# A change to a kernel

A Trainium2 kernel in Tile. Each change is traced through the code before it is run; then its result is given, and at the end why.

## The inputs

From the reference program:

~~~python
D_MODEL = 1024
BATCH = 1
SEQ = 1024
DEPTH = 1
ROPE_THETA = 10000.0
EPS = 1e-6
Q_BLOCK = 128
MLA_HEADS = 4
MLA_Q_RANK = 256
MLA_KV_RANK = 256
MLA_NOPE_DIM = 128
MLA_ROPE_DIM = 64
MLA_V_DIM = 128
DIFF_HEADS = 4
DIFF_QK_DIM = 64
DIFF_V_DIM = 2 * DIFF_QK_DIM
MIX_WIDTH = MLA_HEADS * MLA_V_DIM + DIFF_HEADS * DIFF_V_DIM
IN_SPLITS = (MLA_Q_RANK, MLA_KV_RANK, MLA_ROPE_DIM,
             DIFF_HEADS * 2 * DIFF_QK_DIM, DIFF_HEADS * 2 * DIFF_QK_DIM, DIFF_HEADS * DIFF_V_DIM)
IN_COLS = sum(IN_SPLITS)
N_GROUPS = 4
EXPERTS_PER_GROUP = 8
N_EXPERTS = N_GROUPS * EXPERTS_PER_GROUP
TOP_K = 2
D_EXPERT = 512
MOE_BLOCK = 128
CHUNK = 64
N_MIXERS = 2
CONV_WIDTH = 3
N_HEADS = 16
HEAD_DIM = D_MODEL // N_HEADS
LEFT_CHUNKS = 8
BAND = (LEFT_CHUNKS + 1) * CHUNK
MAX_REL_DIST = 256
N_REL = 2 * MAX_REL_DIST + 1
D_FF = (((8 * D_MODEL + 2) // 3 + 255) // 256) * 256
N_CONV_LAYERS = (DEPTH + N_MIXERS - 1) // N_MIXERS
N_ATTN_LAYERS = DEPTH // N_MIXERS
N_ADA = 6
def setup_inputs(seed=0):
    out = dict(first_inputs(seed))
    for name, value in second_inputs(seed + 1).items():
        if name != "x":
            out[name + "_2"] = value
    return out
def setup_inputs(seed=0):
    import zlib
    import numpy as np
    out = dict(_drawn_inputs(seed))
    spreads = {}
    factors = {'norm1_g': 8.0,
     'q_a_norm_g': 8.0,
     'w_q_up': 2.856,
     'kv_a_norm_g': 8.0,
     'lambda_q1': 8.0,
     'lambda_k1': 2.744,
     'lambda_q2': 200.0,
     'lambda_k2': 2.971,
     'subln_g': 8.0,
     'norm2_g': 4.373,
     'b_router_group': 8.0,
     'b_router_expert': 8.0,
     'norm_gains_2': 3.707}
    for name, (base, spread) in spreads.items():
        noise = np.random.default_rng([zlib.crc32(name.encode()), seed]).standard_normal(out[name].shape)
        drawn = base * np.exp(spread * noise) if base else spread * noise
        out[name] = __import__('jax').numpy.asarray(drawn.astype(out[name].dtype))
    for name, factor in factors.items():
        out[name] = (out[name] * factor).astype(out[name].dtype)
    return out
~~~

## The kernel

This version passes the check below. Parts that the changes do not touch are left out, as marked.

~~~python
import math
from contextlib import ExitStack
import numpy as np
import concourse.bass as bass
import concourse.tile as tile
from concourse import mybir
from concourse.masks import make_identity
from concourse._compat import with_exitstack
F32 = mybir.dt.float32
F32R = mybir.dt.float32r
BF16 = mybir.dt.bfloat16
I32 = mybir.dt.int32
U32 = mybir.dt.uint32
AF = mybir.ActivationFunctionType
OP = mybir.AluOpType
AX = mybir.AxisListType
PSUM = bass.MemoryType.PSUM
P = 128
S = 1024
D = 1024
NT = S // P
KD = D // P
EPS = 1e-6
MH = 4
DH = 4
NE = 32
DE = 512
CAP = 96
FF = 2816
# ... lines 30 to 35 left out
V_QG, V_KVG, V_SUB = 192, 194, 196
NV = 197
@with_exitstack
def block_kernel(ctx: ExitStack, tc: tile.TileContext, a, out, dbg=None, upto=99):
    nc = tc.nc
    pe, act, dve, pool, sp = nc.tensor, nc.scalar, nc.vector, nc.gpsimd, nc.sync
    def spool(name, bufs=1, st=None, **kw):
        return (st or ctx).enter_context(tc.tile_pool(name=name, bufs=bufs, reuse_waits="tile", **kw))
    const = spool("const")
# ... lines 45 to 50 left out
    def p2(name):
        return banks["pool"].tile([P, 1024], F32, name=name, tag="p2", bufs=banks["p2"])
# ... lines 53 to 58 left out
    def f32(t):
        return t.bitcast(F32)
# ... lines 61 to 70 left out
    iot = const.tile([P, P], F32, name="iot")
    fill = const.tile([P, 32], F32, name="fill")
    pool.memset(fill, 0.0)
    pool.iota(iot, pattern=[[1, P]], base=0, channel_multiplier=0, allow_small_or_imprecise_dtypes=True)
# ... lines 75 to 113 left out
        for hf in range(2):
# ... lines 115 to 118 left out
    def colv(name, n=8):
        return const.tile([P, n], F32, name=name)
# ... lines 121 to 141 left out
    def ada_finish(acc, which, h):
# ... lines 143 to 146 left out
        c0 = which * 48 + h * 4
# ... lines 148 to 158 left out
    x1_d = scratch("x1_d", S, D)
    h2_d = scratch("h2_d", S, D)
    ys_d = scratch("ys_d", NE * CAP + 1, D)
# ... lines 162 to 176 left out
        for hf in range(2):
# ... lines 178 to 183 left out
    def wload(src, shape, name="w", tag="wraw"):
        raw = wsp.tile(shape, F32, name=name + "raw", tag=tag)
        sp.dma_start(raw, src)
        return raw
    def wunit(src, shape, name="w", eng=None):
        return wsplit(wload(src, shape, name), name, eng)
    def wsplit(raw, name="w", eng=None):
        shape = list(raw.shape)
        hi = wsp.tile(shape, F32R, name=name + "hi", tag="whi")
        lo = wsp.tile(shape, F32R, name=name + "lo", tag="wlo")
        split(hi, lo, raw, eng)
        return hi, lo
# ... lines 196 to 206 left out
    sp.dma_start(lamv, bass.AP(tensor=a["lams"].tensor, offset=a["lams"].offset, ap=[[0, P], [64, 4], [1, 64]]))
# ... lines 208 to 223 left out
    for n_, k_, ty in (("whi", 3, F32R), ("wlo", 3, F32R)):
# ... lines 225 to 229 left out
        for c0, m in segs:
# ... lines 231 to 250 left out
        return pA.tile([P, S], dt, name=name, tag="hl", bufs=KD + 1)
# ... lines 252 to 278 left out
    def ada_sum(pms, acc, half):
# ... lines 280 to 288 left out
        hs = slice(half * 4, half * 4 + 4)
# ... lines 290 to 308 left out
    def h_feat(k):
        hlo[k] = h_slot("hlo", F32R)
        n_ = 2 if k % 4 == 0 else 1
# ... lines 312 to 358 left out
    def ct_chunk(t, pz, hi, lo):
        junk = pA.tile([P, 256], F32, name="cj", tag="rtmp", bufs=2)
# ... lines 361 to 387 left out
        for hf in range(2):
# ... lines 389 to 394 left out
        for hl in range(2):
# ... lines 396 to 411 left out
        for hl in range(2):
# ... lines 413 to 419 left out
    def kv_up(raw):
        kw = upsplit(raw, V_KVG)
# ... lines 422 to 479 left out
    for i, (kind, c) in enumerate(chunks):
# ... lines 481 to 496 left out
        for t in range(NT):
# ... lines 498 to 509 left out
            else:
                cx = pA.tile([P, 320], F32, name="cx", tag="cx", bufs=2)
                n_ = 320 if kind == "cq" else 256
# ... lines 513 to 521 left out
        for hl, st in enumerate((hi, lo)):
# ... lines 523 to 539 left out
    wsp = spool("wsp", 2, side="right")
    st_r = ctx.enter_context(ExitStack())
    pR = spool("pR", 4, st_r, side="right")
# ... lines 543 to 546 left out
    psum_phase(st2, p2=2, pa=2, pb=2)
    NB = 7
    def opt(name, src, pl=None, tag="op", bufs=NB):
# ... lines 550 to 554 left out
    def load_q(kind, h, qp, q=None):
        if q is None:
# ... lines 557 to 563 left out
    def scores(passes):
        ps = p2("ps")
        for hf in range(2):
            cs = slice(hf * 512, (hf + 1) * 512)
            for i, (l, r) in enumerate(passes):
                pe.matmul(ps[:, cs], lhsT=l, rhs=r[:, cs], start=(i == 0), stop=(i == len(passes) - 1))
        return ps
    def exps(ps, name, l):
        nm = small.tile([P, 1], F32, name="nmx", tag="nmx")
        dve.reduce_max(nm, ps, axis=AX.X, negate=True)
# ... lines 574 to 576 left out
    def pT_tiles():
        return [wsp.tile([P, NT, 256], F32R, name="pt" + tag, tag=tag) for tag in ("whi", "wraw")]
    pt0 = [pT_tiles()]
    class Pair:
# ... lines 581 to 584 left out
        def a(self, j):
            q, kk = self.q, sets[self.kind, self.h][0]
            js = slice(j * P, (j + 1) * P)
# ... lines 588 to 596 left out
            else:
                es, ls_ = [], []
                for m in range(2):
                    ps = scores([(q[:, 2 * m + i, js], kk[m]) for i in range(2)])
                    l = small.tile([P, 1], F32, name="l%d" % m, tag="l%d" % m)
                    es.append(exps(ps, "ed", l))
                    ls_.append(l)
# ... lines 604 to 615 left out
        def b(self, j):
            if j == 0:
                self.ph, self.pl = pt0.pop() if pt0 else pT_tiles()
            e = self.e[j]
            js = slice(j * P, (j + 1) * P)
            for hf in range(2):
# ... lines 622 to 626 left out
                ks = slice(hf * 4, hf * 4 + 4)
                split(self.ph[:, ks, js], self.pl[:, ks, js], ptv)
        def c(self):
            po = pa("po")
            vh, vl = (v.rearrange("p (t d) -> p t d", d=P) for v in sets[self.kind, self.h][1])
            for k in range(NT):
                mm3(po[:, 0:256], vh[:, k, :], vl[:, k, :], self.ph[:, k, :], self.pl[:, k, :], k == 0, k == NT - 1)
# ... lines 634 to 657 left out
            act.copy(rb, po[:, 256:512])
            dst = oT[self.qp][:, self.kind * MH + self.h, :]
            if self.kind == 0:
                dve.tensor_tensor(out=dst, in0=po[:, 0:256], in1=rb, op=OP.mult)
            else:
                dve.scalar_tensor_tensor(out=dst, in0=po[:, 0:256], scalar=g8, in1=rb, op0=OP.mult, op1=OP.mult)
# ... lines 664 to 669 left out
    def proj_load(wv, half, tag="wraw"):
        return [wload(wv[:, :, half * 512 + c * 256: half * 512 + (c + 1) * 256], [P, KD, 256], "wp", tag)
# ... lines 672 to 679 left out
    qq = wsp.tile([P, 2, 4, 256], F32R, name="qq", tag="wlo")
    k0 = opt("k0", dk_d[0], wsp, "wlo", 2)
# ... lines 682 to 689 left out
    oT = [pR.tile([P, MH + DH, 256], F32, name="oT", tag="rraw") for _ in range(4)]
    LAG = 2
    done = None
    for u in range(2 * n + LAG + 1):
# ... lines 694 to 700 left out
        if u == 2 * n - 8:
            g1row = pO.tile([P, D], F32, name="g1row")
            for hf in range(2):
# ... lines 704 to 707 left out
                act.copy(g1row[:, hf * 512:(hf + 1) * 512], pt)
# ... lines 709 to 713 left out
        if done is not None:
# ... lines 715 to 721 left out
    if dbg is not None and upto == 2:
        sp.dma_start(dbg["oT"].rearrange("h p s -> p h s"), oT)
        return
    st2.close()
    st_m = ctx.enter_context(ExitStack())
    PM = 5
    pM = spool("pM", PM, st_m)
    st3 = ctx.enter_context(ExitStack())
    pC = spool("pC", 1, st3)
    psum_phase(st3, pt=2, p2=2, pb=1, pc=1)
    def mod_row(pl, name, col):
        r = pl.tile([P, D], F32, name=name)
        bcast_row(r, col)
# ... lines 735 to 741 stand in the diff
    rank = const.tile([P, NT, 2], F32, name="rank")
    wgt = const.tile([P, NT, 2], F32, name="wgt")
    def o_split(t):
        oh = pC.tile([P, KD, P], F32R, name="oh", tag="oh", bufs=2)
        ol = pC.tile([P, KD, P], F32R, name="ol", tag="ol", bufs=2)
        split(oh, ol, oT[t // 2][:, :, t % 2 * P:(t % 2 + 1) * P])
        return oh, ol
    os_ = [o_split(0), o_split(1)]
    def wq(name, dt=F32):
        return pC.tile([P, 4, 256], dt, name=name, tag="wq", bufs=5)
    for c in (2, 3):
        wo_raw.append([wq("wqraw"), wq("wqraw")])
# ... lines 754 to 759 left out
    xr_ = {}
    def x_load(t):
        xr_[t] = pC.tile([P, D], F32, name="xr", tag="xr", bufs=3)
        sp.dma_start(xr_[t], a["x"][t * P:(t + 1) * P, :])
# ... lines 764 to 772 left out
    def wo_unit(c):
        if c < 3:
            tags = ("whi", "wraw") if c < 2 else ("wlo", "wlo")
            h8, l8 = (wsp.tile([P, KD, 256], F32R, name="wp", tag=tg) for tg in tags)
        hi, lo = [], []
        for q in range(2):
            ks = slice(q * 4, q * 4 + 4)
# ... lines 780 to 786 left out
        wo_u.append((hi, lo))
    def proj_mm(oh, ol, units, ps, c0=0):
        for c, (hi, lo) in enumerate(units):
            for k in range(KD):
                mm3(ps[:, (c0 + c) * 256:(c0 + c + 1) * 256], oh[:, k, :], ol[:, k, :], hi[k], lo[k],
# ... lines 792 to 796 left out
    def router_setup():
        pl = pc("sr")
        for k in range(KD):
            pe.matmul(pl[:, 0:40], lhsT=modv[:, 24 + k:25 + k].to_broadcast([P, P]), rhs=wr[:, k, :],
                      start=(k == 0), stop=(k == KD - 1))
        dve.tensor_tensor(out=br, in0=pl[:, 0:40], in1=br, op=OP.add)
        for k in range(KD):
            pool.tensor_scalar(wra[:, k, :], wr[:, k, :], ac2[:, k:k + 1], None, op0=OP.mult)
    def router(t, xT, r):
        pl = pc("lgt")
        for k in range(KD):
            pe.matmul(pl[:, 0:40], lhsT=xT[:, k, :], rhs=wra[:, k, :], start=(k == 0), stop=(k == KD - 1))
        sm = lambda n, sh, dt=F32: pC.tile([P] + sh, dt, name=n, tag=n, bufs=2)
        lg = sm("lg", [40])
        dve.scalar_tensor_tensor(out=lg, in0=pl[:, 0:40], scalar=r, in1=br, op0=OP.mult, op1=OP.add)
# ... lines 812 to 816 left out
        dve.tensor_scalar(pen, iot[:, 0:4], gi, -1e30, op0=OP.not_equal, op1=OP.mult)
# ... lines 818 to 824 left out
        dve.tensor_copy(eid[:, t, :], j8[:, 0:2])
        ohe, ohr = sm("ohe", [2, NE]), sm("ohr", [2, P])
        for k in range(2):
            dve.tensor_scalar(ohe[:, k, :], iot[:, 0:NE], eid[:, t, k:k + 1], None, op0=OP.is_equal)
        mb = sm("mb", [NE], BF16)
        dve.tensor_tensor(out=mb, in0=ohe[:, 0, :], in1=ohe[:, 1, :], op=OP.add)
        pr = pb("prk")
        pe.matmul(pr[:, 0:NE], lhsT=ltri, rhs=mb, start=True, stop=True)
        pe.matmul(pr[:, NE:2 * NE], lhsT=onesb, rhs=mb, start=True, stop=True)
        gx, ge, gs = sm("gx", [5]), sm("ge", [5]), sm("gs", [1])
        dve.tensor_tensor(out=gx[:, 4:5], in0=e8[:, 1:2], in1=e8[:, 0:1], op=OP.subtract)
        dve.tensor_scalar(gx[:, 0:4], lg[:, 0:4], m8[:, 0:1], None, op0=OP.subtract)
        act.activation(ge, gx, AF.Exp)
        rk = sm("rk", [NE])
        dve.tensor_tensor(out=rk, in0=pr[:, 0:NE], in1=cnt, op=OP.add)
        jk = sm("jk", [NE])
        for k in range(2):
            dve.scalar_tensor_tensor(out=jk, in0=rk, scalar=1.0, in1=ohe[:, k, :], op0=OP.mult, op1=OP.mult,
                                     accum_out=rank[:, t, k:k + 1])
            dve.tensor_scalar(ohr[:, k, :], iot, rank[:, t, k:k + 1], None, op0=OP.is_equal)
        dve.reduce_sum(gs, ge[:, 0:4], axis=AX.X)
# ... lines 846 to 848 left out
        ev = sm("ev", [2, 2, NE])
        for k in range(2):
            for i, v in enumerate((tokv[:, t:t + 1], wgt[:, t, k:k + 1])):
                dve.tensor_scalar(ev[:, k, i, :], ohe[:, k, :], v, None, op0=OP.mult)
        pt = pb("ptb")
        for k in range(2):
            pe.matmul(pt[:, 0:2 * NE], lhsT=ohr[:, k, :], rhs=ev[:, k].rearrange("p a b -> p (a b)"),
                      start=(k == 0), stop=(k == 1))
        dve.tensor_tensor(out=tbl, in0=tbl, in1=pt[:, 0:2 * NE].rearrange("p (a b) -> p a b", b=NE), op=OP.add)
        dve.tensor_tensor(out=cnt, in0=pr[:, NE:2 * NE], in1=cnt, op=OP.add)
    def x1_tile(t, pm):
        ts = slice(t * P, (t + 1) * P)
        x1 = xr_.pop(t)
        for hf in range(2):
            hs = slice(hf * 512, (hf + 1) * 512)
            dve.tensor_tensor(out=x1[:, hs], in0=pm[:, hs], in1=x1[:, hs], op=OP.add)
        if t + 2 < NT:
            x_load(t + 2)
        (act if t == NT - 1 else sp).dma_start(x1_d[ts, :], x1)
        xT = pC.tile([P, KD, P], F32, name="x1T", tag="x1T", bufs=1)
        for hf in range(2):
# ... lines 870 to 873 left out
            (dve.tensor_copy if hf else act.copy)(xT[:, hf * 4:hf * 4 + 4, :], pt.rearrange("p (k n) -> p k n", n=P))
# ... lines 875 to 881 left out
        (act if t == NT - 1 else sp).dma_start(h2_d[ts, :], h2)
    for c in range(2):
        wo_unit(c)
    pms = [p2("pm0"), p2("pm1")]
# ... lines 886 to 895 left out
    for t in range(2, NT):
        oo = o_split(t)
        pm = p2("pm")
        proj_mm(*oo, wo_u, pm)
        x1_tile(t, pm)
    idxg = const.tile([P, NE], I32, name="idxg")
    dve.tensor_scalar(idxg, tbl[:, 0], 4096.0, None, op0=OP.add)
    cmax = const.tile([P, 1], F32, name="cmax")
# ... lines 904 to 915 stand in the diff
        for nm, src in (("idxg", idxg), ("idxs", idxs), ("wsl", wsl), ("cnt", cnt), ("modv", modv)):
            sp.dma_start(dbg[nm], src)
        return
    st3.close()
    st_o.close()
    st4 = ctx.enter_context(ExitStack())
    pD = spool("pD", 2, st4)
    psum_phase(st4, p2=2, pa=2, pb=2)
    h2f = h2_d
    g_r = a["w_expert_gate"].rearrange("e (k p) f -> e p k f", p=P)
    u_r = a["w_expert_up"].rearrange("e (k p) f -> e p k f", p=P)
    d_r = a["w_expert_down"].rearrange("e (k p) f -> e p k f", p=P)
    XG = 3
    for n_, k_, ty in (("draw", 3, F32), ("whi", 1, F32R)):
        pD.tile([P, 4, DE], ty, name=n_, tag=n_, bufs=k_)
    xg = [pD.tile([P, D], F32, name=f"xg{i}", bufs=1) for i in range(XG)]
    for t_ in xg:
        pool.memset(t_, 0.0)
    HN = 3
    junkx = pD.tile([P, 1], F32, name="junkx", bufs=1)
    uc = [0]
# ... lines 937 to 943 stand in the diff
        uc[0] += 1
# ... lines 945 to 951 stand in the diff
        hi = (wsp if i % 3 < 2 else pD).tile(shape, F32R, name="mhi", tag="whi", bufs=2 if i % 3 < 2 else 1)
        for h in range(2 if i == NU - 1 else 1):
            m = slice(h * shape[1] // 2, (h + 1) * shape[1] // 2) if i == NU - 1 else slice(0, shape[1])
            act.copy(hi[:, m], raw[:, m])
        lo = wsp.tile(shape, F32R, name="mlo", tag="wlo")
        for h in range(2):
            m = slice(h * shape[1] // 2, (h + 1) * shape[1] // 2)
            eng = pool if i < 2 or i == NU - 1 else dve
            eng.tensor_tensor(out=lo[:, m], in0=raw[:, m], in1=f32(hi[:, m]), op=OP.subtract)
        return hi, lo
    def gather(e):
        pool.indirect_dma_start(out=xg[e % XG][:CAP], out_offset=None, in_=h2f,
                                in_offset=bass.IndirectOffsetOnAxis(ap=idxg[:CAP, e:e + 1], axis=0),
                                bounds_check=S - 1, oob_is_err=False)
    def x_t(e):
        xh = pD.tile([P, KD, CAP], F32R, name="xh", tag="xh")
        xl = pD.tile([P, KD, CAP], F32R, name="xl", tag="xl")
        for hf in range(2):
            pt = pb("xT")
            for j in range(4):
                c = (hf * 4 + j) * P
                pe.transpose(pt[:, j * CAP:(j + 1) * CAP], xg[e % XG][:CAP, c:c + P], ident[:CAP, :CAP])
            ptv = pt[:, 0:4 * CAP].rearrange("p (k n) -> p k n", n=CAP)
            ks = slice(hf * 4, hf * 4 + 4)
            act.copy(xh[:, ks], ptv)
            dve.tensor_tensor(out=xl[:, ks], in0=ptv, in1=f32(xh[:, ks]), op=OP.subtract)
        return xh, xl
    def gate_up(e, xt, qs=(0, 1), ps=None):
        xh, xl = xt
        if ps is None:
            ps = p2("gu")
        for q in qs:
            for i, src in enumerate((g_r, u_r)):
                hi, lo = munit(src[e, :, q * 4:q * 4 + 4, :], [P, 4, DE])
                for k in range(4):
                    kk = q * 4 + k
                    mm3(ps[:CAP, i * 512:(i + 1) * 512], xh[:, kk, :], xl[:, kk, :], hi[:, k, :], lo[:, k, :],
                        kk == 0, kk == 7)
        return ps
    def act_s(e, ps):
        sg = pD.tile([P, DE], F32, name="sg", tag="sg", bufs=1)
        sg = sg[:CAP]
        act.activation(sg, ps[:CAP, 0:512], AF.Silu)
        dve.tensor_tensor(out=sg, in0=sg, in1=ps[:CAP, 512:1024], op=OP.mult)
        return sg
    def act_t(e, sg):
        pt = pb("aT")
        for j in range(4):
            pe.transpose(pt[:, j * CAP:(j + 1) * CAP], sg[:, j * P:(j + 1) * P], ident[:CAP, :CAP])
        ah = pD.tile([P, 4, CAP], F32R, name="ah", tag="ah", bufs=1)
# ... lines 1002 to 1012 stand in the diff
                    hs = slice(hf * 512, (hf + 1) * 512)
                    mm3(py[hf][:CAP], ah[:, kk, :], al[:, kk, :], hi[:, k, hs], lo[:, k, hs], kk == 0, kk == 3)
        y = pD.tile([P, D], F32, name="ysb", tag="ysb", bufs=3)[:CAP]
        for hf in range(2):
# ... lines 1017 to 1023 stand in the diff
    gu = gate_up(0, xts[0])
    xts[1] = x_t(1)
    g2row = pD.tile([P, D], F32, name="g2row", bufs=1)
    for hf in range(2):
        pt = pa("g2r")
        for j in range(4):
            pe.transpose(pt[:, j * P:(j + 1) * P], modv[:, 40 + hf * 4 + j:41 + hf * 4 + j].to_broadcast([P, P]), ident)
        act.copy(g2row[:, hf * 512:(hf + 1) * 512], pt)
    for e in range(NE):
        if XG <= e + 2 < NE:
            gather(e + 2)
        sg = act_s(e, gu)
        if e == 1:
            zr = pD.tile([P, 1], F32, name="zr", bufs=1)
            dve.tensor_scalar(zr[0:1], sg[0:1, 0:1], 3e38, 0.0, op0=OP.is_gt, op1=OP.mult)
            dve.tensor_tensor(out=cmaxi[0:1], in0=cmax[0:1], in1=zr[0:1], op=OP.add)
        if e + 1 < NE:
            gu = gate_up(e + 1, xts[e + 1], (0,))
        at = act_t(e, sg)
        if e + 1 < NE:
            gate_up(e + 1, xts[e + 1], (1,), gu)
# ... lines 1045 to 1050 stand in the diff
    def overflow():
        stc = ExitStack()
        cp = spool("cold", 1, stc)
        psum_phase(stc, p2=1, pa=2, pb=2)
        def ct(name, sh, dt=F32):
            return cp.tile([P] + sh, dt, name=name)
        nx, tmp = ct("nx", [NE]), ct("ctmp", [NE])
        dve.tensor_scalar(nx, cnt, float(CAP), None, op0=OP.is_gt)
        for j in range(2, S // CAP + 1):
            dve.tensor_scalar(tmp, cnt, float(CAP * j), None, op0=OP.is_gt)
            dve.tensor_tensor(out=nx, in0=nx, in1=tmp, op=OP.add)
        cum = nx
        for i in range(5):
            sh = 1 << i
            nxt = ct(f"cum{i}", [NE])
            dve.tensor_copy(nxt, cum)
            dve.tensor_tensor(out=nxt[:, sh:], in0=cum[:, sh:], in1=cum[:, :NE - sh], op=OP.add)
            cum = nxt
        first = ct("xfirst", [NE])
        dve.tensor_tensor(out=first, in0=cum, in1=nx, op=OP.subtract)
        ntot = ct("ntot", [1], I32)
        dve.tensor_copy(ntot, cum[:, NE - 1:NE])
        be = ct("be", [XB])
        for x in range(XB):
            dve.tensor_scalar(tmp, cum, float(x), None, op0=OP.is_le)
            dve.reduce_sum(be[:, x:x + 1], tmp, axis=AX.X)
        dve.tensor_scalar(be, be, float(NE - 1), None, op0=OP.min)
        blk, t2 = ct("blk", [NT, 2]), ct("t2", [NT, 2])
        dve.tensor_scalar(blk, rank, float(CAP), None, op0=OP.is_ge)
        for j in range(2, S // CAP + 1):
            dve.tensor_scalar(t2, rank, float(CAP * j), None, op0=OP.is_ge)
            dve.tensor_tensor(out=blk, in0=blk, in1=t2, op=OP.add)
        pos = ct("pos", [NT, 2])
        dve.scalar_tensor_tensor(out=pos, in0=blk, scalar=-float(CAP), in1=rank, op0=OP.mult, op1=OP.add)
        xid = ct("xid", [NT, 2])
        oh = ct("ohx", [NE])
        for t in range(NT):
            for k in range(2):
                dve.tensor_scalar(oh, iot[:, 0:NE], eid[:, t, k:k + 1], None, op0=OP.is_equal)
                dve.tensor_tensor(out=oh, in0=oh, in1=first, op=OP.mult)
                dve.reduce_sum(xid[:, t, k:k + 1], oh, axis=AX.X)
# ... lines 1092 to 1097 left out
        for t in range(NT):
            for k in range(2):
                dve.tensor_scalar(ohp, iot, pos[:, t, k:k + 1], None, op0=OP.is_equal)
                dve.tensor_scalar(vals[:, 1, :], iot[:, 0:XB], xid[:, t, k:k + 1], None, op0=OP.is_equal)
                dve.tensor_scalar(vals[:, 0, :], vals[:, 1, :], tokv[:, t:t + 1], None, op0=OP.mult)
                dve.tensor_scalar(vals[:, 2, :], vals[:, 1, :], wgt[:, t, k:k + 1], None, op0=OP.mult)
                dve.tensor_scalar(vals[:, 1, :], vals[:, 1, :], float(k), None, op0=OP.mult)
                pe.matmul(ptab[:, 0:3 * XB], lhsT=ohp, rhs=vals.rearrange("p a b -> p (a b)"),
                          start=(t == 0 and k == 0), stop=(t == NT - 1 and k == 1))
# ... lines 1107 to 1109 left out
        for hf in range(2):
# ... lines 1111 to 1114 left out
            act.copy(grow[:, hf * 512:(hf + 1) * 512], pt)
        zero = ct("cy", [D])
        dve.memset(zero, 0.0)
        for t in range(2 * NT):
# ... lines 1119 to 1122 left out
        with tc.For_i(0, nreg, 1):
            sel, pick = ct("sel", [XB]), ct("pick", [4])
            junk = ct("sjunk", [XB])
            dve.tensor_scalar(sel, iot[:, 0:XB], ctr, None, op0=OP.is_equal)
            for i, src in enumerate((xtab[:, 0, :], xtab[:, 1, :], xtab[:, 2, :], be)):
                dve.tensor_tensor(out=junk, in0=src, in1=sel, op=OP.mult)
                dve.reduce_sum(pick[:, i:i + 1], junk, axis=AX.X)
            dve.tensor_scalar(ctr, ctr, 1.0, None, op0=OP.add)
            gi, si, ei = ct("xgi", [1], I32), ct("xsi", [1], I32), ct("xei", [1], I32)
# ... lines 1132 to 1136 left out
            ereg = nc.sync.value_load(ei[0:1, 0:1], min_val=0, max_val=NE - 1)
            xc = ct("xc", [D])
            pool.memset(xc, 0.0)
            pool.indirect_dma_start(out=xc, out_offset=None, in_=h2_d,
                                    in_offset=bass.IndirectOffsetOnAxis(ap=gi[:, 0:1], axis=0),
                                    bounds_check=S - 1, oob_is_err=False)
            xT_ = ct("xcT", [KD, P])
            for hf in range(2):
# ... lines 1145 to 1148 left out
                act.copy(xT_[:, hf * 4:hf * 4 + 4, :], pt.rearrange("p (k n) -> p k n", n=P))
            ps = p2("cgu")
            for i, src in enumerate((a["w_expert_gate"], a["w_expert_up"])):
                wv = src[bass.ds(ereg, 1), :, :].rearrange("e (k p) f -> p (e k) f", p=P)
                w_ = ct("cw%d" % i, [KD, DE])
# ... lines 1154 to 1164 left out
            act.copy(aT, pt.rearrange("p (k n) -> p k n", n=P))
            w_ = cp.tile([P, 4, D], F32, name="cw2", tag="cw0")
            sp.dma_start(w_, a["w_expert_down"][bass.ds(ereg, 1), :, :].rearrange("e (k p) f -> p (e k) f", p=P))
            yc = ct("cy", [D])
            for hf in range(2):
                hs = slice(hf * 512, (hf + 1) * 512)
                py = pa("cy")
                for k in range(4):
                    pe.matmul(py, lhsT=aT[:, k, :], rhs=w_[:, k, hs], start=(k == 0), stop=(k == 3))
                dve.scalar_tensor_tensor(out=yc[:, hs], in0=py, scalar=pick[:, 2:3], in1=grow[:, hs],
                                         op0=OP.mult, op1=OP.mult)
            pool.indirect_dma_start(out=yo_d, out_offset=bass.IndirectOffsetOnAxis(ap=si[:, 0:1], axis=0),
                                    in_=yc, in_offset=None, bounds_check=2 * S - 1, oob_is_err=False)
        for t in range(NT):
            if t < len(xr_):
                xo = xr_[t]
            else:
                xo = ct("grow", [D])
                sp.dma_start(xo, x1_d[t * P:(t + 1) * P, :])
            for k in range(2):
                yo = ct(("cy", "xc")[k], [D])
                sp.dma_start(yo, yo_d[k * S + t * P:k * S + (t + 1) * P, :])
                dve.tensor_tensor(out=xo, in0=xo, in1=yo, op=OP.add)
            if t >= len(xr_):
                sp.dma_start(x1_d[t * P:(t + 1) * P, :], xo)
# ... lines 1190 to 1213 stand in the diff
    if dbg is not None and upto == 4:
        sp.dma_start(dbg["ys"], ys_d)
        return
    st_h = ctx.enter_context(ExitStack())
    pH = spool("pH", 1, st_h)
    st_ps = ctx.enter_context(ExitStack())
    psum_phase(st_ps, pt=2, p2=3)
    def mcol(name, sc0, gofs):
# ... lines 1222 to 1227 left out
        dve.tensor_tensor(out=c, in0=modv[:, g0:g0 + 8], in1=vec[:, gofs:gofs + 8], op=OP.mult)
        return c
    bcast_row(fnrow, vec[:, V_FN:V_FN + 8])
    act.activation(small.tile([P, 1], F32, name="sqt"), fnrow[:, 0:1], AF.Sqrt, scale=0.0)
    am_c = mcol("am_c", 56, V_NG)
    bcast_row(amrow, am_c)
    pt = ptb("smT")
    pe.transpose(pt[0:KD, 0:P], modv[:, 48:56], ident)
# ... lines 1236 to 1242 stand in the diff
        sq = pl.tile([P, width], F32, name="sqj", tag="sqj", bufs=1)
        ss = small.tile([P, 1], F32, name="sst", tag="sst")
        act.activation(sq, src, AF.Square, accum_out=ss)
        return ss
# ... lines 1247 to 1291 stand in the diff
        dve.scalar_tensor_tensor(out=v[:, 1:2], in0=ss[:, 1:2], scalar=-0.5 / D, in1=ss[:, 0:1],
                                 op0=OP.mult, op1=OP.add)
        r = small.tile([P, 2], F32, name="cn_r", tag="cnr")
        act.activation(r, v, AF.Sqrt, scale=-2.0)
        dve.reciprocal(r, r)
        for i in (1, 0):
            y, e = r[:, i:i + 1], small.tile([P, 1], F32, name="cn_e", tag="ne1")
            dve.scalar_tensor_tensor(out=e, in0=y, scalar=v[:, i:i + 1], in1=y, op0=OP.mult, op1=OP.mult)
            dve.scalar_tensor_tensor(out=y, in0=e, scalar=1.5, in1=y, op0=OP.add, op1=OP.mult)
        if t == NT - 1:
            dve.tensor_tensor(out=r[:, 0:1], in0=r[:, 0:1], in1=gate[:, 0:1], op=OP.mult)
        if t < 2:
            dg = const.tile([P, P], F32, name="diag", tag="diag", bufs=2)
            dve.tensor_scalar(dg, ident, r[:, 1:2], None, op0=OP.mult)
            for hf in range(2):
                pt = ptb("hT")
                ks = slice(hf * 4, hf * 4 + 4)
                rs = sel8[:, ks].rearrange("c k n -> c (k n)")
                pe.matmul(pt, lhsT=smh, rhs=rs, start=True, stop=False)
                pe.matmul(pt, lhsT=sml, rhs=rs, start=False, stop=False)
                for j in range(4):
                    c = (hf * 4 + j) * P
                    pe.matmul(pt[:, j * P:(j + 1) * P], lhsT=x2[:, c:c + P], rhs=dg, start=False, stop=j == 3)
                split(hh[:, ks, ts], hl[:, ks, ts], pt.rearrange("p (k n) -> p k n", n=P))
        else:
            h_rows(t, xa, r[:, 1:2], amrow, smrow, x2, hh, hl, pool if t<7 else dve)
        act.activation(xb, xa, AF.Copy, scale=r[:, 0:1])
        sp.dma_start(x3_d[ts, :], xb)
    st5.close()
    st_r.close()
    pY = spool("pY", 1, side="right")
    def slot(tag, *sh, dt=F32):
        return pY.tile([P, *sh], dt, name="s_" + tag, tag=tag)
    cc, adt, uu, sw = slot("cc", 2, S), slot("st", 4, 512), slot("uu", 2, S), slot("sw", 4, 4, P)
    st6 = ctx.enter_context(ExitStack())
    pF = spool("pF", 1, st6)
    def feat_acc(ps, hi, lo, j, n0, n):
        cs, ns = slice(j * P, (j + 1) * P), slice(n0, n0 + n)
        for k in range(KD):
            mm3(ps[:, ns], hi[:, k, cs], lo[:, k, cs], hh[:, k, ns], hl[:, k, ns], k == 0, k == KD - 1)
    def feat_mm(hi, lo, j):
        ps = p2("fm")
        ada_step(3)
        for hf in range(2):
            feat_acc(ps, hi, lo, j, hf * 512, 512)
        return ps
    H = 512
    def wino_b(pl):
        hq = lambda k, c: [x[:, k * 4:k * 4 + 4, c * H:(c + 1) * H] for x in (hh, hl)]
        b = {"11": hq(0, 0), "21": hq(1, 0), "12": hq(0, 1), "22": hq(1, 1), "T4": hq(0, 1)}
        for i in (1, 2, 3):
            b[f"T{i}"] = [pl.tile([P, 4, H], F32R, name=f"t{i}{x}", tag=f"t{i}{x}") for x in "hl"]
        return b
    def wino_tmp(pl):
        return [pl.tile([P, H], F32, name=n_, tag=n_) for n_ in ("p1c", "u2", "u3")]
    def wino_t(b, pl, t4, e3=None):
        def sub(eng, dst, x, y):
            eng.tensor_tensor(out=dst, in0=x, in1=y, op=OP.subtract)
        for q in range(4):
            cs = slice(q * P, (q + 1) * P)
            v = lambda n_: [f32(y[:, :, cs]) for y in b[n_]]
            t1, t2, t3 = (x.rearrange("p (k n) -> p k n", n=P) for x in wino_tmp(pl))
            t4q = t4[:, :, cs]
            def put_t(eng, n_, src):
                act.copy(b[n_][0][:, :, cs], src)
                sub(eng, b[n_][1][:, :, cs], src, f32(b[n_][0][:, :, cs]))
# ... lines 1358 to 1369 left out
    def wino_t4(b, t4):
        for q in range(4):
            cs = slice(q * P, (q + 1) * P)
            split(b["T4"][0][:, :, cs], b["T4"][1][:, :, cs], t4[:, :, cs])
    def w_sums(sw, raw):
# ... lines 1375 to 1377 left out
        pool.tensor_tensor(out=sw[:, 1], in0=a11, in1=a21, op=OP.subtract)
        pool.tensor_tensor(out=sw[:, 2], in0=sw[:, 0], in1=a11, op=OP.subtract)
        pool.tensor_tensor(out=sw[:, 3], in0=a12, in1=sw[:, 2], op=OP.subtract)
    def w_pair(name):
        return [wsp.tile([P, 4, 4, P], F32R, name=name + x, tag="w" + x) for x in ("hi", "lo")]
# ... lines 1383 to 1392 left out
    def wino(units, load, sw, b, pl, handle, last=None):
# ... lines 1394 to 1396 left out
        for i, u in enumerate(units):
# ... lines 1398 to 1403 left out
            dst, fin, end = handle(u)
            p1c, u2, u3 = wino_tmp(pl)
            def prod(w, j, n_):
                ps = pb("wm")
                ada_step(1 + (j == 0))
                for k in range(4):
                    mm3(ps, w[0][:, j, k, :], w[1][:, j, k, :], b[n_][0][:, k, :], b[n_][1][:, k, :], k == 0, k == 3)
# ... lines 1411 to 1413 left out
            act.copy(p1c, prod(w1, 0, "11"))
# ... lines 1415 to 1417 left out
            add(dst(1), ps, u2)
            add(dst(3), ps, u3)
# ... lines 1420 to 1422 left out
            add(dst(0), prod(w2, 0, "21"), p1c)
            fin(0)
            add(dst(2), prod(w2, 1, "T4"), u3)
            fin(2)
            add(dst(1), prod(w2, 2, "22"), dst(1))
# ... lines 1428 to 1431 left out
    def ada_conv():
        wv = a["ada_w_2"].rearrange("(k p) n -> p k n", p=P)
        steps = [(h, k) for h in range(4, 12) for k in range(KD)]
        def load(n_):
            if n_ < len(steps):
                h, k = steps[n_]
                sp.dma_start(adt[:, n_ % 3, :], wv[:, k, h * 512:(h + 1) * 512])
        load(0)
        load(1)
        for n_, (h, k) in enumerate(steps):
            load(n_ + 2)
            raw = adt[:, n_ % 3, :]
# ... lines 1444 to 1455 left out
    cg[0] = const.tile([P, 16], F32, name="cact3", tag="gate2")
# ... lines 1457 to 1464 left out
    pss = {x: p2("fm") for x in ((0, 0), (0, 1), (1, 0))}
    for n0 in range(0, S, 256):
        for (i, j), ps in pss.items():
            feat_acc(ps, *first_u[i], j, n0, 256)
    for j in range(2):
        act.copy(cc[:, j], pss[0, j])
    bw = wino_b(pF)
    t4 = adt
    for j in range(2):
        ps = pss.get((1, j)) or feat_mm(*first_u[1], j)
# ... lines 1475 to 1484 left out
    for j in range(2):
        act.copy(cc[:, j], feat_mm(*nu, j))
# ... lines 1487 to 1489 left out
    def c_handle(u):
        i, jp = u
        blk = lambda x: (lambda n_: x[:, n_ // 2, n_ % 2 * H:n_ % 2 * H + H])
        cb, ub = blk(cc), blk(uu)
        def fin(n_):
            if i == 2:
                (pool if n_ > 1 else dve).tensor_tensor(out=ub(n_), in0=ub(n_), in1=cb(n_), op=OP.mult)
            elif i == 0:
                (pool if n_ > 1 else dve).tensor_tensor(out=cb(n_), in0=ub(n_), in1=cb(n_), op=OP.mult)
# ... lines 1499 to 1526 left out
    for n_, (hf, kp) in enumerate((hf, kp) for hf in range(2) for kp in range(4)):
        ks, ts = slice(kp * 2, kp * 2 + 2), slice(hf * 512, (hf + 1) * 512)
        if kp < 3:
            y_ = yr[:, (3 * hf + kp) % 2]
# ... lines 1531 to 1534 left out
    hh, hl = h2h, h2l
# ... lines 1536 to 1599 left out
    def gu_raw(u):
        g, up = u
        c0 = up * FF + g * 256
# ... lines 1603 to 1624 left out
    def f_handle(u):
# ... lines 1626 to 1635 left out
        dst = ao if up else av
# ... lines 1637 to 1653 left out
    psum_phase(ctx, pb=8)
# ... lines 1655 to 1658 left out
    for n_, k_, w_ in (("s1", 7, 2), ("s2", 7, 2), ("yy", 8, 2), ("pp", 2, 4)):
# ... lines 1660 to 1663 left out
    def p_tile(src, src2=None):
        i = pc_[0] % 6
        pc_[0] += 1
        pl, tag, nb = ((wsp, "whi", 2), (wsp, "wlo", 2), (pK, "pp", 2))[(0, 1, 0, 1, 2, 2)[i]]
# ... lines 1668 to 1819 left out
~~~

## The check

Each version is built for the chip and then run in the instruction-level simulator with its race detector on. The run must end, and the outputs must be finite and agree with the reference within bounds. A version can fail by a data race, a semaphore race, a deadlock, NaN or inf, wrong values, a read of memory that it has not written, or a refusal by the build. The simulator fills memory that was never written with NaN and refuses most reads of bytes that still belong to an earlier tile. Tile gives a tile its slot at its first write; tiles of one tag take their slots in the order in which the code first writes them, while other ready work may be reordered; a deadlock over slots is found when the kernel is built.

## Change 1, to the kernel above

~~~diff
--- before.py
+++ after.py
@@ -735,7 +735,7 @@
         return r
     cnt = const.tile([P, NE], F32, name="cnt")
     pool.memset(cnt, 0.0)
-    sp.dma_start(ys_d[NE * CAP:NE * CAP + 1, :].rearrange("o (p f) -> (o p) f", p=NE), cnt[0:NE, :])
+    sp.dma_start(ys_d[(NE - 1) * CAP:(NE - 1) * CAP + 1, :].rearrange("o (p f) -> (o p) f", p=NE), cnt[0:NE, :])
     tbl = const.tile([P, 2, NE], F32, name="tbl")
     pool.memset(tbl, 0.0)
     eid = const.tile([P, NT, 2], F32, name="eid")
@@ -904,12 +904,16 @@
     dve.reduce_max(cmax, cnt, axis=AX.X)
     cmaxi = const.tile([P, 1], I32, name="cmaxi")
     wsl = tbl[:, 1]
+    ZR = (NE - 1) * CAP
     idxy = const.tile([P, NT, 2], I32, name="idxy")
+    idxf = const.tile([P, 2, 2], I32, name="idxf")
     iy, io_ = (const.tile([P, NT, 2], F32, name=n_) for n_ in ("iy", "io"))
     dve.scalar_tensor_tensor(out=iy, in0=eid, scalar=float(CAP), in1=rank, op0=OP.mult, op1=OP.add)
-    dve.tensor_scalar(io_, rank, float(CAP), 1e6, op0=OP.is_ge, op1=OP.mult)
-    dve.tensor_tensor(out=iy, in0=iy, in1=io_, op=OP.add)
-    dve.tensor_scalar(idxy, iy, float(NE * CAP), None, op0=OP.min)
+    dve.tensor_scalar(io_, eid, float(NE - 1), None, op0=OP.is_equal)
+    dve.scalar_tensor_tensor(out=iy, in0=iy, scalar=-float(ZR), in1=io_, op0=OP.add, op1=OP.add)
+    dve.scalar_tensor_tensor(out=iy, in0=rank, scalar=float(CAP), in1=iy, op0=OP.is_lt, op1=OP.mult)
+    dve.tensor_scalar(idxy, iy, float(ZR), None, op0=OP.add)
+    dve.tensor_scalar(idxf, iy[:, 0:2], 0.0, float(ZR), op0=OP.min, op1=OP.add)
     if dbg is not None and upto == 3:
         sp.dma_start(dbg["x1"], x1_d)
         sp.dma_start(dbg["h2"], h2_d)
@@ -937,7 +941,8 @@
     rawp = [(pM, "mraw", PM)] * PM + [(pR, "rraw", 4)] * 4 + [(wsp, "wraw", 2)] * 2
     rawp += [(pD, "draw", HN)] * HN
     NU = 6 * NE
-    rawe = [(pM, "mraw", PM)] * PM + [(wsp, "wraw", 2)] * 2 + [(pR, "rraw", 4)] * 4 + [(pD, "draw", HN)] * HN
+    rawq = [rawp[p_ % len(rawp)] for p_ in range(NU + 9)
+            if not (1 <= p_ // len(rawp) <= 9 and p_ % len(rawp) == p_ // len(rawp))]
     raws = []
     def munit(src, shape):
         i = uc[0]
@@ -945,7 +950,7 @@
         if i == 2:
             for r_ in raws[:2]:
                 dve.tensor_tensor(out=junkx, in0=r_[:, 0, 0:1], in1=xg[0][:, 0:1], op=OP.add)
-        pl, tag, nb = (rawp if i < len(rawp) else rawe)[i % len(rawp)]
+        pl, tag, nb = rawq[i]
         raw = pl.tile(shape, F32, name="mraw", tag=tag, bufs=nb)
         raws.append(raw)
         sp.dma_start(raw, src)
@@ -1002,11 +1007,40 @@
         al = pD.tile([P, 4, CAP], F32R, name="al", tag="al", bufs=1)
         split(ah.rearrange("p k n -> p (k n)"), al.rearrange("p k n -> p (k n)"), pt[:, 0:4 * CAP])
         return ah, al
+    xr_ = []
+    def x1_load(t):
+        x_ = pR.tile([P, 2, D], F32, name="x1r", tag="rraw")
+        sp.dma_start(x_, x1_d[t * P:(t + 2) * P, :].rearrange("(t p) d -> p t d", p=P))
+        xr_.extend([x_[:, 0, :], x_[:, 1, :]])
+    def ygather(t, k, idx):
+        n_ = ZR if idx is idxf else NE * CAP
+        pool.indirect_dma_start(out=xr_[t], out_offset=None, in_=ys_d[0:n_ + 1, :], bounds_check=n_,
+                                in_offset=bass.IndirectOffsetOnAxis(ap=idx[:, t, k:k + 1], axis=0),
+                                compute_op=OP.add, oob_is_err=True)
+    def last_rows():
+        tk = pD.tile([P, 2], F32, name="tk", bufs=1)
+        oh = pD.tile([P, 2, P], F32R, name="ohl", bufs=1)
+        for t in range(2):
+            dve.tensor_scalar(tk[:, t:t + 1], tbl[:, 0, NE - 1:NE], 4096.0 - t * P, None, op0=OP.add)
+            dve.tensor_scalar(oh[:, t], iot, tk[:, t:t + 1], None, op0=OP.is_equal)
+        return oh
     def down(e, at):
         ah, al = at
         py = [pa("y0"), pa("y1")]
         for q in range(2):
+            if e == NE - 1 and q:
+                x1_load(0)
+                for t in range(2):
+                    ygather(t, 0, idxf)
             hi, lo = munit(d_r[e, :, q * 2:q * 2 + 2, :], [P, 2, D])
+            if e == NE - 1 and q:
+                for t in range(2):
+                    ygather(t, 1, idxf)
+                first_r.append(cload(1, 0))
+                for t in range(2, NT, 2):
+                    x1_load(t)
+                first_r.append(cload(2, 0))
+                oh_.append(last_rows())
             for hf in range(2):
                 for k in range(2):
                     kk = q * 2 + k
@@ -1017,7 +1051,18 @@
             hs = slice(hf * 512, (hf + 1) * 512)
             dve.scalar_tensor_tensor(out=y[:, hs], in0=py[hf][:CAP], scalar=wsl[:CAP, e:e + 1], in1=g2row[:CAP, hs],
                                      op0=OP.mult, op1=OP.mult)
-        (sp if e >= NE - 2 else pool).dma_start(ys_d[e * CAP:(e + 1) * CAP, :], y)
+            if e == NE - 1:
+                if not yhl:
+                    yhl.extend(pD.tile([P, D], F32R, name="y" + n_, tag="ysb", bufs=3) for n_ in "hl")
+                yh, yl = (yhl[i][:CAP, hs] for i in range(2))
+                act.copy(yh, y[:, hs])
+                dve.tensor_tensor(out=yl, in0=y[:, hs], in1=f32(yh), op=OP.subtract)
+        (sp if e >= NE - 2 else pool).dma_start(ys_d[e * CAP + (e == NE - 1):(e + 1) * CAP + (e == NE - 1), :], y)
+    wc = a["conv_w_in_2"].rearrange("(k p) n -> p k n", p=P)
+    def cload(i, jp):
+        c0 = i * D + jp * 256
+        return wload(wc[:, :, c0:c0 + 256], [P, KD, 256], "cw")
+    first_r, oh_, yhl = [], [], []
     for e in range(XG):
         gather(e)
     xts = {0: x_t(0)}
@@ -1045,6 +1090,13 @@
         if e + 2 < NE:
             xts[e + 2] = x_t(e + 2)
         down(e, at)
+    for t in range(2):
+        pl = p2("yl")
+        for hf in range(2):
+            hs = slice(hf * 512, (hf + 1) * 512)
+            for i, y_ in enumerate(yhl):
+                pe.matmul(pl[:, hs], lhsT=oh_[0][:CAP, t], rhs=y_[:CAP, hs], start=i == 0, stop=i == 1)
+        dve.tensor_tensor(out=xr_[t], in0=pl, in1=xr_[t], op=OP.add)
     st4.close()
     st_m.close()
     XB = 24
@@ -1190,24 +1242,12 @@
         stc.close()
     st5 = ctx.enter_context(ExitStack())
     pE = spool("pE", 1, st5, side="right")
-    wc = a["conv_w_in_2"].rearrange("(k p) n -> p k n", p=P)
     fnrow, amrow = (pE.tile([P, D], F32, name=n_) for n_ in ("fnrow", "amrow"))
     sqj = pE.tile([P, D], F32, name="sqj")
     sel8 = pE.tile([KD, KD, P], F32R, name="sel8")
     dve.tensor_copy(sel8, ident[0:KD, 0:KD, None].to_broadcast([KD, KD, P]))
-    def cload(i, jp):
-        c0 = i * D + jp * 256
-        return wload(wc[:, :, c0:c0 + 256], [P, KD, 256], "cw")
     def cunit(i, jp):
         return wsplit(cload(i, jp), "cw")
-    first_r = [cload(1, 0)]
-    xr_ = []
-    def x1_load(t):
-        x_ = pR.tile([P, 2, D], F32, name="x1r", tag="rraw")
-        sp.dma_start(x_, x1_d[t * P:(t + 2) * P, :].rearrange("(t p) d -> p t d", p=P))
-        xr_.extend([x_[:, 0, :], x_[:, 1, :]])
-    for t in (0, 2):
-        x1_load(t)
     creg = nc.values_load(cmaxi[0:1, 0:1], min_val=0, max_val=S)
     with tc.If(creg > CAP):
         overflow()
@@ -1236,7 +1276,7 @@
     smrow = mod_row(pE, "smrow", modv[:, 48:56])
     smh, sml = (pE.tile([KD, P], F32R, name=n_) for n_ in ("smh", "sml"))
     split(smh, sml, pt[0:KD, 0:P])
-    first_u = [wsplit(first_r[0], "cw")]
+    first_u = [wsplit(r_, "cw") for r_ in first_r]
     def hsplit():
         return (pH.tile([P, KD, S], F32R, name="hh", tag="hhi"), pH.tile([P, KD, S], F32R, name="hl", tag="hlo"))
     def sumsq(pl, src, width):
@@ -1247,45 +1287,21 @@
     gate = const.tile([P, 16], F32, name="gate2", tag="gate2")
     pool.memset(gate, 1.0)
     hh, hl = hsplit()
-    junk = const.tile([P, 1], F32, name="junk")
-    xb_ = {}
-    def ygather(t, k):
-        kw = dict(compute_op=OP.add, oob_is_err=True)
-        dst = xr_[t]
-        if k and t < 2:
-            dst = xb_[t] = pE.tile([P, D], F32, name="xb", tag="xb", bufs=4)
-            kw = dict(oob_is_err=False)
-        pool.indirect_dma_start(out=dst, out_offset=None, in_=ys_d, bounds_check=NE * CAP,
-                                in_offset=bass.IndirectOffsetOnAxis(ap=idxy[:, t, k:k + 1], axis=0), **kw)
-    GO = [[(t, 0), (t, 1)] for t in range(NT)]
+    for t in range(2, NT, 2):
+        for k in range(2):
+            for t_ in (t, t + 1):
+                ygather(t_, k, idxy)
     for t in range(NT):
         ts = slice(t * P, (t + 1) * P)
         xa = pE.tile([P, D], F32, name="xa", tag="xa", bufs=4)
-        if t not in xb_:
-            xb_[t] = pE.tile([P, D], F32, name="xb", tag="xb", bufs=4)
+        xb = pE.tile([P, D], F32, name="xb", tag="xb", bufs=2)
         x2 = xr_[t]
-        for q in GO[t]:
-            ygather(*q)
-        xb = xb_[t]
-        late = {0: NU - 2, 2: NU - 1}
-        if t in late:
-            dve.tensor_tensor(out=junk, in0=raws[late[t]][:, 0, 0:1], in1=(x2 if t >= 2 else xb)[:, 0:1], op=OP.add)
-            x1_load(4 + 2 * (late[t] == NU - 1))
-        if t == 1:
-            dve.tensor_tensor(out=junk, in0=raws[NU - 4][:, 0, 0:1], in1=x2[:, 0:1], op=OP.add)
-            first_r.append(cload(2, 0))
-            first_u.append(wsplit(first_r[1], "cw"))
-        if t == 6:
-            for r_ in first_r:
-                dve.tensor_tensor(out=junk, in0=r_[:, 0, 0:1], in1=x2[:, 0:1], op=OP.add)
-        if t < 2:
-            dve.tensor_tensor(out=x2, in0=x2, in1=xb, op=OP.add)
         ss = small.tile([P, 2], F32, name="ssc", tag="ssc")
         act.activation(sqj, x2, AF.Square, accum_out=ss[:, 0:1])
         dve.tensor_tensor(out=xa, in0=x2, in1=fnrow, op=OP.mult)
         act.activation(sqj, xa, AF.Square, accum_out=ss[:, 1:2])
         if t < 2:
-            (pool if t else dve).tensor_tensor(out=x2, in0=xa, in1=amrow, op=OP.mult)
+            dve.tensor_tensor(out=x2, in0=xa, in1=amrow, op=OP.mult)
         v = small.tile([P, 2], F32, name="vc", tag="vc")
         dve.tensor_scalar(v[:, 0:1], ss[:, 0:1], -0.5 / D, -0.5 * EPS, op0=OP.mult, op1=OP.add)
         dve.tensor_scalar(ss[:, 0:1], v[:, 0:1], EPS, None, op0=OP.mult)
~~~

### Trace

1. The hunks in order.
 - `cnt` zero row: its DRAM row moves from 3072 to 31*96 = 2976.
 - Index block: `idxy` is recomputed around `ZR`, and a new const tile `idxf` [P,2,2] I32 is added.
 - `rawq` replaces `rawp`/`rawe` for the tags mraw (5), rraw (4), wraw (2) and draw (3).
 - `munit` picks `rawq[i]`.
 - `x1_load`, `ygather` and `last_rows` are defined before `down`. Inside `down(31)` come x1 loads, gathers for token tiles 0 and 1, both `cload`s and the one-hot tiles.
 - `down(31)` also splits y into `yhl` (tag ysb) and stores to rows 2977..3072.
 - After the loop, a matmul per token tile adds expert 31's rows to `xr_[0]` and `xr_[1]` (PSUM tag p2).
 - The old `cload`, `x1_load` and `xr_` go from their later place; `first_u` splits both raws.
 - The norm loop loses `xb_`, `GO`, `late` and `junk`. Gathers for tiles 2..7 stand before the loop, and xb has 2 buffers.

2. Row arithmetic. `iy = 96*eid + rank`, then `iy - 2976 + (eid==31)`, then times `(rank < 96)`, then plus 2976.
 - Expert 0, rank 0 gives 0. Expert 30, rank 95 gives 2975.
 - Expert 31, rank 0 gives 2977, and rank 95 gives 3072.
 - Any rank of 96 or more gives 2976, the zero row.
 - Stores: `ys_d[e * CAP + (e == NE - 1):...]` covers 0..2975 for e = 0..30 and 2977..3072 for e = 31, 96 rows each.
 The zero store covers 2976 (32 partitions of 32 values, 1024 in all). All 3073 rows are written once and none overlap. The in-place `iy` operands have identical shape and offset, element for element.

3. `idxf = min(iy, 0) + 2976`. Expert 31 has iy of 1..96, so it maps to the zero row; every other expert keeps its row. The range is 0..2976, equal to `bounds_check=n_` with n_ = ZR, so `oob_is_err=True` cannot fire. For `idxy` the maximum 3072 equals `NE * CAP`. All values are small integers, exact in fp32.

4. Does expert 31's share reach tiles 0 and 1 exactly once? `tbl[:, 0, 31]` holds token minus 4096 at partition = rank, as `idxg` (plus 4096) shows.
 - `tk` for t=0 is the token; for t=1 it is token - 128. An empty slot gives 4096 or 3968, which matches no `iot` value 0..127.
 - `oh[:, t]` is [slot, token], so with K = 96 slots the output is [128 tokens, 512].
 - The rhs is y after `wsl` and `g2row`, the same quantity that is stored to DRAM.
 A token with its other expert elsewhere gets that one through `idxf`. No double count: tiles 0 and 1 are gathered only with `idxf`, and the later loop starts at `range(2, NT, 2)`. Values close.

5. Operands. `oh`, `yh` and `yl` are F32R written by DVE or ACT, and both matmul operands are F32R on partitions 0..95. `pl[:, hs]` is 512 fp32, one bank, with `start=i == 0, stop=i == 1`: one group per bank, in line with the Trainium skill's PSUM page on `first_mm`. The final add has one PSUM input and one SBUF input on VectorE, and writes SBUF. No PSUM operand goes to GpSimd.

6. `rawq` count. p runs 0..200 and removes p = 15, 30, 45, 60, 75, 90, 105, 120, 135 (quotient equals remainder, 1..9). That is 9 removals, leaving 192 = NU. Trips:
 - i = 0..13 is p = 0..13, as before.
 - i = 14 is p14 (mraw) and i = 15 is p16 (mraw).
 - i = 191 is p200, remainder 4, mraw.
 - i = 178..181 is p187..190, rraw; i = 182, 183 is wraw; 184..186 draw; 187..191 mraw.
 A skipped position only shortens that tag's turn in one cycle. The next tile of the tag takes a slot from an older unit, whose readers precede it.

7. Can the new loads close a cycle over slots? Unit numbering: gate_up(0) is 0..3, then six per expert. So gate_up(30) is 178..181, down(29) is 182..183, gate_up(31) is 184..187, down(30) is 188..189, and down(31) is 190 and 191.
 - `x1_load(0)` stands before unit 191 and needs the rraw slot of unit 178, consumed in trip e = 29.
 - The three later x1 loads need 179..181.
 - The two `cload`s need wraw slots of 182 and 183, consumed in down(29).
 Every slot's last reader lies in an earlier part of the program. The four x1r tiles fill rraw exactly and no fifth follows in print. All these tiles are [P, 2048] fp32, 8 KiB, the size of the old ones. No cycle.

8. ysb has 3 buffers. At e = 31, `y` takes the slot of y(28), then `yh` that of y(29), then `yl` that of y(30). Releases wait for the stores of those tiles: y(29) on the Pool queue, issued before any `ygather`, and y(30) on SP. Neither store waits on y(31). First writes come in the order y, yh, yl, since `yhl.extend` is inside hf = 0 and reused at hf = 1. The store of y(31) reads `y`, which has its own slot.

9. GpSimd queue. The k=0 gathers wait for x1r(0) and the store of y(30); unit 191's `lo` subtraction on `pool` stands behind. Does y(30) need that subtraction? Its y is from down(30), units 188 and 189, whose `lo` goes to `dve`. So no loop. Unit 191's DMA on SP stands after x1r(0), whose slot is free by step 7.

10. DRAM ordering. The early gathers read `ys_d[0:n_ + 1, :]` = rows 0..2976; y(31) writes 2977..3072. No byte is shared, so no order is needed. The rows read were written by e ≤ 30 or the zero store, program-earlier overlapping accesses. The late gathers read all 3073 rows and follow y(31) in program. The Trainium skill's DMA page warns that an accumulating DMA loses another write to the same bytes without a semaphore wait. Here x1r load, k=0, k=1 and the DVE add all name `xr_[t]`, so overlapping accesses to one tile get dependencies from Tile. One partition per row means no duplicate destination.

11. Names. `x_load` and `x1_tile` used `xr_` as a dict; their last call is x1_tile(7), before `xr_ = []` runs. `cload`, `first_r`, `oh_` and `yhl` are bound after `def down` but before its first call. `oh_` is filled in down(31) before the matmul. Removed `junk`, `xb_`, `GO` and `rawe` have no further printed use; omitted lines cannot be judged.

12. `overflow()` now sees `len(xr_)` = 8, so all eight tiles take the extra rows in SBUF. The x1_d write-back branch is not taken, and nothing reloads x1_d afterwards, so nothing is lost. Additions in a different order only change rounding.

13. Norm loop. `first_u` makes two whi and two wlo tiles, wsp having 2 of each. `xb` is first written by the ACT Copy at the end of each trip and stored; two buffers rotate behind the store. The removed `junk` reads only touched raws and x2; their results fed nothing printed. `x2` for t < 2 is complete after the p2 add, and for t ≥ 2 after two gathers.

14. Space. pD grows by `ohl` (1 KiB) and `tk`, and const by `idxf` (16 bytes). The printed pools at that phase are mraw 40, rraw 32, wsp about 48 and pD about 77 KiB, near 197 KiB. const and small are partly left out, so the total cannot be formed. pE shrinks by two 4 KiB buffers.

15. Weighing: no certain fault was met. The riskiest new access is the early accumulate gather in down(31) beside the store of y(31); `in_=ys_d[0:n_ + 1, :]` with n_ = ZR, and the shifted store, keep them apart. The remaining doubt is the unseen space total. The forecast is a pass.

Verdict before the run: it passes the check (chance of passing: 83 in 100).

### Result

The version passed the check.

## Why change 1 passed

A near version was refused by the build:

~~~text
ValueError: Not enough space for pool "pX" with 9.03125 kb per partition, max_allocated=0 in MemoryType.SB. There was 2.1875 kb per partition left
  Pool allocated at kernel.py:43
  line 1834, in kernel: block_kernel(tc, aps, out)
~~~

From that version to this one (the hunks that bear on the fault; 2 others are left out):

~~~diff
--- before.py
+++ after.py
@@ -925,6 +925,4 @@
     st4 = ctx.enter_context(ExitStack())
     pD = spool("pD", 2, st4)
-    st_x = ctx.enter_context(ExitStack())
-    pX = spool("pX", 1, st_x, side="right")
     psum_phase(st4, p2=2, pa=2, pb=2)
     h2f = h2_d
@@ -1015,11 +1013,12 @@
         sp.dma_start(x_, x1_d[t * P:(t + 2) * P, :].rearrange("(t p) d -> p t d", p=P))
         xr_.extend([x_[:, 0, :], x_[:, 1, :]])
-    def ygather(t, k, idx=None):
-        pool.indirect_dma_start(out=xr_[t], out_offset=None, in_=ys_d, bounds_check=NE * CAP,
-                                in_offset=bass.IndirectOffsetOnAxis(ap=(idx or idxy)[:, t, k:k + 1], axis=0),
+    def ygather(t, k, idx):
+        n_ = ZR if idx is idxf else NE * CAP
+        pool.indirect_dma_start(out=xr_[t], out_offset=None, in_=ys_d[0:n_ + 1, :], bounds_check=n_,
+                                in_offset=bass.IndirectOffsetOnAxis(ap=idx[:, t, k:k + 1], axis=0),
                                 compute_op=OP.add, oob_is_err=True)
     def last_rows():
-        tk = pX.tile([P, 2], F32, name="tk")
-        oh = pX.tile([P, 2, P], F32R, name="ohl")
+        tk = pD.tile([P, 2], F32, name="tk", bufs=1)
+        oh = pD.tile([P, 2, P], F32R, name="ohl", bufs=1)
         for t in range(2):
             dve.tensor_scalar(tk[:, t:t + 1], tbl[:, 0, NE - 1:NE], 4096.0 - t * P, None, op0=OP.add)
@@ -1054,14 +1053,15 @@
                                      op0=OP.mult, op1=OP.mult)
             if e == NE - 1:
+                if not yhl:
+                    yhl.extend(pD.tile([P, D], F32R, name="y" + n_, tag="ysb", bufs=3) for n_ in "hl")
                 yh, yl = (yhl[i][:CAP, hs] for i in range(2))
                 act.copy(yh, y[:, hs])
                 dve.tensor_tensor(out=yl, in0=y[:, hs], in1=f32(yh), op=OP.subtract)
-        (sp if e >= NE - 2 else pool).dma_start(ys_d[e * CAP:(e + 1) * CAP, :], y)
+        (sp if e >= NE - 2 else pool).dma_start(ys_d[e * CAP + (e == NE - 1):(e + 1) * CAP + (e == NE - 1), :], y)
     wc = a["conv_w_in_2"].rearrange("(k p) n -> p k n", p=P)
     def cload(i, jp):
         c0 = i * D + jp * 256
         return wload(wc[:, :, c0:c0 + 256], [P, KD, 256], "cw")
-    first_r, oh_ = [], []
-    yhl = [pX.tile([P, D], F32R, name="y" + n_) for n_ in ("h", "l")]
+    first_r, oh_, yhl = [], [], []
     for e in range(XG):
         gather(e)
@@ -1091,4 +1091,11 @@
             xts[e + 2] = x_t(e + 2)
         down(e, at)
+    for t in range(2):
+        pl = p2("yl")
+        for hf in range(2):
+            hs = slice(hf * 512, (hf + 1) * 512)
+            for i, y_ in enumerate(yhl):
+                pe.matmul(pl[:, hs], lhsT=oh_[0][:CAP, t], rhs=y_[:CAP, hs], start=i == 0, stop=i == 1)
+        dve.tensor_tensor(out=xr_[t], in0=pl, in1=xr_[t], op=OP.add)
     st4.close()
     st_m.close()
@@ -1281,15 +1288,8 @@
     pool.memset(gate, 1.0)
     hh, hl = hsplit()
-    for t in range(2):
-        pl = p2("yl")
-        for hf in range(2):
-            hs = slice(hf * 512, (hf + 1) * 512)
-            for i, y_ in enumerate(yhl):
-                pe.matmul(pl[:, hs], lhsT=oh_[0][:CAP, t], rhs=y_[:CAP, hs], start=i == 0, stop=i == 1)
-        dve.tensor_tensor(out=xr_[t], in0=pl, in1=xr_[t], op=OP.add)
     for t in range(2, NT, 2):
         for k in range(2):
             for t_ in (t, t + 1):
-                ygather(t_, k)
+                ygather(t_, k, idxy)
     for t in range(NT):
         ts = slice(t * P, (t + 1) * P)
@@ -1335,5 +1335,4 @@
         sp.dma_start(x3_d[ts, :], xb)
     st5.close()
-    st_x.close()
     st_r.close()
     pY = spool("pY", 1, side="right")
~~~

The tightest place is SBUF space. Expert 31's split output and the one-hot tiles need room. In the near version they sat in a pool of their own, `pX = spool("pX", 1, st_x, side="right")`. `yhl` took two [P, 1024] fp32 tiles, 8 KiB per partition; `ohl` 1 KiB; `tk` 8 bytes, 0.03125 KiB when padded to 32. That is 9.03125 KiB, exactly the message's figure, against 2.1875 KiB left. `pX` also stayed open until `st_x.close()`, after `st5`; the message does not name the phase that was short.

The passing version takes `yhl` from `tag="ysb", bufs=3`, buffers `pD` already has, so only `tk` and `ohl` (1.03125 KiB) are new there. The `yl` matmuls now stand before `st4.close()`, so nothing of these tiles has to outlive `pD`. The rule, that open pools must fit a partition together, is the message's. The slot reuse is sound: `y`, `yh`, `yl` take the slots of y(28), y(29), y(30), and none of their stores needs anything that expert 31 writes to `ysb`.

The early gathers are kept off the late store by `in_=ys_d[0:n_ + 1, :]` with `n_ = ZR` (rows 0 to 2976) and the store's shift to rows 2977 to 3072.

On a chip. No chip run of this version is shown, and a pass in the simulator leaves that open.

The trace in hindsight. The forecast was right. Steps 7 to 10 decided it: slot order, `ysb` reuse, Pool queue and disjoint DRAM rows. Recounted: 9 removals leave 192 units, units 178 to 181 are rraw, 190 and 191 belong to down(31). Step 13 is false in "The removed `junk` reads only touched raws and x2": the block at t = 0 read `xb`, and that at t = 6 read `first_r`. Step 14 rested on left-out lines for const and small, and left the space total open; its 77 KiB for `pD` is the figure without the new `ohl`, so the printed pools recount to about 198 KiB, not 197, and it did not set the removed `junk` off against `idxf` in const. The result settles that doubt. Step 11 left unseen uses of the removed names open; the pass settles that too.

To carry over. When a change keeps tiles across phases in a new pool, add its bytes to every phase where it is open; taking them from a tag whose older tiles are already stored, and finishing their reads before that pool closes, avoids most of the cost.
